# A change to a kernel

A Trainium2 kernel in Tile. Each change is traced through the code before it is run; then its result is given, and at the end why.

## The inputs

From the reference program:

~~~python
D_MODEL = 2048
BATCH = 1
SEQ = 256
DEPTH = 1
HEAD_DIM = 128
N_HEADS_A = 8
N_HEADS_B = 8
MIX_WIDTH = (N_HEADS_A + N_HEADS_B) * HEAD_DIM
KV_RANK = 256
IDX_HEADS = 16
IDX_DIM = 64
TOPK_MAX = 256
N_BUCKETS = 32
MAX_DISTANCE = 128
D_FF = 5632
CONV_WIDTH = 3
Q_BLOCK = 128
EPS = 1e-6
COL_SIZES = (
    N_HEADS_A * HEAD_DIM,
    KV_RANK,
    IDX_HEADS * IDX_DIM,
    IDX_DIM,
    IDX_HEADS,
    N_HEADS_B * HEAD_DIM,
    N_HEADS_B * HEAD_DIM,
    N_HEADS_B * HEAD_DIM,
    N_HEADS_B,
)
D_IN = sum(COL_SIZES)
kernel_name = 'hymba_dsa_fox_convffn_layer'
_drawn_inputs = setup_inputs
def setup_inputs(seed: int = 0) -> dict:
    key = jax.random.key(seed)
    ks = jax.random.split(key, 15)
    f32 = jnp.float32
    n = lambda k, s: jax.random.normal(k, s, f32)
    return {
        'x': n(ks[0], (BATCH, SEQ, D_MODEL)),
        'w_in': n(ks[1], (DEPTH, D_MODEL, D_IN)) * D_MODEL ** -0.5,
        'kv_norm_g': 1.0 + 0.02 * n(ks[2], (DEPTH, KV_RANK)),
        'w_uk': n(ks[3], (DEPTH, N_HEADS_A, HEAD_DIM, KV_RANK)) * KV_RANK ** -0.5,
        'w_uv': n(ks[4], (DEPTH, N_HEADS_A, KV_RANK, HEAD_DIM)) * KV_RANK ** -0.5,
        't5_table': 0.5 * n(ks[5], (N_BUCKETS, N_HEADS_A)),
        'fgate_b': 3.0 + 0.1 * n(ks[6], (DEPTH, N_HEADS_B)),
        'w_o': n(ks[7], (DEPTH, MIX_WIDTH, D_MODEL)) * MIX_WIDTH ** -0.5,
        'norm1_g': 1.0 + 0.02 * n(ks[8], (DEPTH, D_MODEL)),
        'norm2_g': 1.0 + 0.02 * n(ks[9], (DEPTH, D_MODEL)),
        'w_up': n(ks[10], (DEPTH, D_MODEL, 2 * D_FF)) * D_MODEL ** -0.5,
        'conv_w': 0.5 * n(ks[11], (DEPTH, CONV_WIDTH, 2 * D_FF)),
        'conv_b': 0.02 * n(ks[12], (DEPTH, 2 * D_FF)),
        'w_down': n(ks[13], (DEPTH, D_FF, D_MODEL)) * D_FF ** -0.5,
        'final_g': 1.0 + 0.02 * n(ks[14], (D_MODEL,)),
    }
def setup_inputs(seed=0):
    import zlib
    import numpy as np
    out = dict(_drawn_inputs(seed))
    spreads = {}
    factors = {'kv_norm_g': 8.0, 'fgate_b': 35.696, 'norm2_g': 4.828, 'conv_b': 4.455, 'final_g': 7.749}
    for name, (base, spread) in spreads.items():
        noise = np.random.default_rng([zlib.crc32(name.encode()), seed]).standard_normal(out[name].shape)
        drawn = base * np.exp(spread * noise) if base else spread * noise
        out[name] = __import__('jax').numpy.asarray(drawn.astype(out[name].dtype))
    for name, factor in factors.items():
        out[name] = (out[name] * factor).astype(out[name].dtype)
    return out
~~~

## The kernel

This version passes the check below.

~~~python
import math
from contextlib import ExitStack
import numpy as np
import concourse.bass as bass
import concourse.tile as tile
from concourse import mybir
from concourse._compat import with_exitstack
from concourse.masks import make_identity
F32 = mybir.dt.float32
F32R = mybir.dt.float32r
AF = mybir.ActivationFunctionType
ALU = mybir.AluOpType
T = 256
DM = 2048
KT = DM // 128
FF = 5632
FT = FF // 128
EPS = 1e-6
BIG = 1e30
HEADS = 8
NB, MAXD = 32, 128
G1, G2, GF, KVG, FB, CW, CB = 0, 16, 32, 48, 50, 51, 51 + 264
NVEC = CB + 88
NG = CW
SQ, TK, KV, SLE = 3000, 2600, 1500, 0
WARM = 9
SL = 1400
RAW, WB, LOOK = 3, 4, 2
MANUAL = ("PE", "Activation", "DVE", "Pool")
@with_exitstack
def layer(ctx: ExitStack, tc: tile.TileContext, xT: bass.AP, vec: bass.AP, onehot: bass.AP,
          table: bass.AP, win: bass.AP, wkv: bass.AP, wo: bass.AP, wup: bass.AP, wdn: bass.AP,
          out: bass.AP):
    nc = tc.nc
    pe, act, dve, pool = nc.tensor, nc.scalar, nc.vector, nc.gpsimd
    PSUM = bass.MemoryType.PSUM
    const = ctx.enter_context(tc.tile_pool(name="const", bufs=1))
    wpool = ctx.enter_context(tc.tile_pool(name="weights", bufs=1))
    tmp = ctx.enter_context(tc.tile_pool(name="tmp", bufs=2))
    psa = ctx.enter_context(tc.tile_pool(name="psa", bufs=3, space=PSUM))
    psb = ctx.enter_context(tc.tile_pool(name="psb", bufs=5, space=PSUM))
    dram = ctx.enter_context(tc.tile_pool(name="dram", bufs=1, space=bass.MemoryType.DRAM))
    ctx.enter_context(tc.manual_schedule(engines={getattr(mybir.EngineType, e) for e in MANUAL}))
    def f32(ap):
        return ap.bitcast(F32)
    clock = [0.0]
    queue = []
    def step(job):
        try:
            job[0] += next(job[1])
        except StopIteration:
            queue.remove(job)
    def due():
        return min(queue, key=lambda j: j[0])
    def tick(ns):
        clock[0] += ns
        while queue and due()[0] <= clock[0]:
            step(due())
    def advance():
        clock[0] = max(clock[0], due()[0])
        step(due())
    def later(gen, lag=0):
        job = [clock[0] + lag, gen]
        queue.append(job)
        return job
    def finish(*jobs):
        while any(j in queue for j in jobs):
            advance()
    def wait(*jobs):
        while any(j in queue for j in jobs):
            yield 200
    vt = const.tile([128, NVEC], F32, name="vt")
    x_sb = const.tile([128, KT, T], F32, name="x_sb")
    xg = const.tile([128, KT, 2, T], F32R, name="xg")
    ident = const.tile([128, 128], F32, name="ident")
    ones = const.tile([128, 2], F32, name="ones")
    mhalf = const.tile([128, 2], F32, name="mhalf")
    dve.memset(ones, 1.0)
    act.activation(mhalf, ones, AF.Copy, scale=-0.5)
    def split(h, l, src, scale=None, n=T):
        if scale is None:
            act.activation(h, src, AF.Copy)
            yield 250 + n * 0.85
            dve.tensor_sub(l, src, f32(h))
        else:
            act.activation(h, src, AF.Copy, scale=scale)
            yield 250 + n * 0.85
            dve.scalar_tensor_tensor(l, src, scale, f32(h), op0=ALU.mult, op1=ALU.subtract)
        yield 200 + n * 1.1
    class Stream:
        def __init__(self):
            self.loads, self.pieces, self.loaded, self.taken = [], [], 0, 0
            self.ready = {}
        def add(self, src, n, before=None, cuts=None):
            for o in range(0, n, 1024):
                self.pieces.append((len(self.loads), o, min(1024, n - o), before))
            self.loads.append((src, n, cuts))
        def load(self, upto):
            while self.loaded <= min(upto, len(self.loads) - 1):
                src, n, cuts = self.loads[self.loaded]
                raw = wpool.tile([128, 2048], F32, name="raw", bufs=RAW)
                self.loads[self.loaded] = raw
                cuts = cuts or [(0, n, None)]
                for o, e, other in cuts:
                    if other:
                        other()
                    nc.sync.dma_start(raw[:, o:e], src[:, o:e])
                self.loaded += 1
        def prepare(self, i):
            e, o, n, before = self.pieces[i]
            if o == 0:
                self.load(e + RAW - 1)
            wh = wpool.tile([128, 1024], F32R, name="wh", bufs=WB)
            wl = wpool.tile([128, 1024], F32R, name="wl", bufs=WB)
            raw = self.loads[e]
            xs = before(o // 1024) if before else []
            m = 512 if i < 2 else n
            for c in range(0, n, m):
                for k in xs[c // 512:(c + m) // 512]:
                    act.activation(xg[:, k, 0], x_sb[:, k], AF.Copy, scale=vt[:, G1 + k:G1 + k + 1])
                act.activation(wh[:, c:c + m], raw[:, o + c:o + c + m], AF.Copy)
            yield 300 + n * 0.85
            for c in range(0, n, m):
                for k in xs[c // 512:(c + m) // 512]:
                    dve.scalar_tensor_tensor(xg[:, k, 1], x_sb[:, k], vt[:, G1 + k:G1 + k + 1], f32(xg)[:, k, 0],
                                             op0=ALU.mult, op1=ALU.subtract)
                dve.tensor_sub(wl[:, c:c + m], raw[:, o + c:o + c + m], f32(wh)[:, c:c + m])
            self.ready[i] = (wh, wl)
        def take(self):
            i = self.taken
            self.taken += 1
            for n in range(LOOK + 1) if i == 0 else [LOOK]:
                if i + n < len(self.pieces):
                    later(self.prepare(i + n), 0 if i else 1200 * n)
            while i not in self.ready:
                advance()
            return self.ready.pop(i)
    ws = Stream()
    def mac(acc, wh, wl, r, first, last):
        pe.matmul(acc, wh, r, start=first, stop=False, skip_group_check=True)
        pe.matmul(acc[:, 0], wl, r[:, 0], start=False, stop=last, skip_group_check=True)
    def evict(acc, out=None):
        t = tmp.tile([128, T], F32, name="ev_t")
        act.activation(t, acc[:, 1], AF.Copy)
        yield 550
        u = tmp.tile([128, T], F32, name="ev_u", bufs=3) if out is None else out
        dve.tensor_add(u, acc[:, 0], t)
        yield 500
        return u
    def proj(n, rhs):
        acc = psa.tile([128, 2, T], F32, name="acc")
        for k in range(n):
            if k % 8 == 0:
                wh, wl = ws.take()
            c = slice(k % 8 * 128, k % 8 * 128 + 128)
            mac(acc, wh[:, c], wl[:, c], rhs(k), k == 0, k == n - 1)
            tick(325)
        return acc
    def xrhs(k):
        return xg[:, k]
    def square_sums(parts, sqsum, first, last):
        for tt in range(2):
            pe.matmul(parts[tt], sqsum[:, tt * 128:tt * 128 + 128], ones[:, 0:1], start=first, stop=last,
                      skip_group_check=True)
    def sum_banks():
        return [psb.tile([128, 512], F32, name="att")[:, 0:1] for _ in range(2)]
    def token_scale(sqsums, width):
        yield SL
        parts = sum_banks()
        for n, q in enumerate(sqsums):
            square_sums(parts, q, n == 0, n == len(sqsums) - 1)
        yield 700
        r = yield from inverse_root(parts, width)
        return r
    def inverse_root(parts, width):
        v = tmp.tile([128, 2], F32, name="ts_v")
        for tt in range(2):
            dve.tensor_scalar(v[:, tt:tt + 1], parts[tt], 1.0 / width, EPS, op0=ALU.mult, op1=ALU.add)
        yield 200
        r = tmp.tile([128, 2], F32, name="ts_r")
        e = tmp.tile([128, 2], F32, name="ts_e")
        pool.tensor_tensor(r, v, mhalf, op=ALU.pow)
        yield 850
        r2 = tmp.tile([128, 2], F32, name="ts_r2")
        dve.tensor_mul(e, r, r)
        dve.scalar_tensor_tensor(e, v, -0.5, e, op0=ALU.mult, op1=ALU.mult)
        dve.scalar_tensor_tensor(r2, e, 1.5, r, op0=ALU.add, op1=ALU.mult)
        yield 800
        return r2
    def along_free(r):
        yield SL
        ps = psb.tile([128, 512], F32, name="att")
        for tt in range(2):
            pe.matmul(ps[:, tt * 128:tt * 128 + 128], r[:, tt:tt + 1].to_broadcast([128, 128]), ident,
                      start=True, stop=True)
        yield 900
        return ps[:, :T]
    with ExitStack() as mctx:
        mixp = mctx.enter_context(tc.tile_pool(name="mixp", bufs=1))
        mix = mixp.tile([128, 16, 2, T], F32R, name="mix")
        with ExitStack() as actx:
            ap1 = actx.enter_context(tc.tile_pool(name="ap1", bufs=1))
            ap2 = actx.enter_context(tc.tile_pool(name="ap2", bufs=2))
            sq = ap1.tile([128, T], F32, name="sqsum", tag="tm")
            rs1 = ap1.tile([128, 2], F32, name="rs1")
            rb = ap1.tile([128, T], F32, name="rb")
            rbq = ap1.tile([128, T], F32, name="rbq")
            def squares(c):
                s4 = ap1.tile([128, 4, T], F32, name="s4", tag="e0")
                act.activation(s4, x_sb[:, 4 * c:4 * c + 4], AF.Square)
                yield 1200
                p4 = sq if c == 0 else tmp.tile([128, T], F32, name="p4", bufs=1)
                dve.tensor_reduce(p4, s4.rearrange("p k t -> p t k"), axis=mybir.AxisListType.X, op=ALU.add)
                yield 1300
                if c:
                    pool.tensor_add(sq, sq, p4)
                    yield 900
            def norm1():
                yield from wait(*sqjobs)
                r = yield from token_scale([sq], DM)
                dve.tensor_copy(rs1, r)
                ps = yield from along_free(r)
                act.activation(rb, ps, AF.Copy)
                act.activation(rbq, ps, AF.Copy, scale=128.0 ** -0.5)
                yield 900
            sqjobs = []
            def split_x(c):
                def before(n):
                    if n == 1:
                        sqjobs.append(later(squares(c), SQ))
                    return [4 * c + 2 * n, 4 * c + 2 * n + 1]
                return before
            def load_x(a, b):
                def go():
                    if a == 0:
                        nc.sync.dma_start(vt[:, :NG], vec[:, :NG])
                    nc.sync.dma_start(x_sb[:, a:b], xT[:, a:b])
                return go
            ws.add(win[0], 2048, split_x(0), [(0, 512, load_x(0, 1)), (512, 1024, load_x(1, 2)), (1024, 1536, load_x(2, 4)),
                                         (1536, 2048, None)])
            for c in range(1, 4):
                ws.add(win[c], 2048, split_x(c), [(0, 1024, load_x(4 * c, 4 * c + 2)),
                                                     (1024, 2048, load_x(4 * c + 2, 4 * c + 4))])
            for n in range(4, 35):
                if n == 33:
                    ws.add(wkv[0], 1024)
                ws.add(win[n], 2048)
            for pr in range(4):
                ws.add(win[35 + 2 * pr], 2048)
                if pr < 3:
                    ws.add(wkv[pr + 1], 1024)
                ws.add(win[36 + 2 * pr], 2048)
            for n in range(16):
                ws.add(wo[n], 2048)
            for n in range(88):
                ws.add(wup[n], 2048)
            for n in range(16):
                for c in (0, 2048, 4096):
                    m = min(2048, FF - c)
                    ws.add(wdn[n][:, c:c + m], m)
            ws.load(1)
            nc.sync.dma_start(vt[:, NG:], vec[:, NG:])
            make_identity(nc, ident)
            accs = [psa.tile([128, 2, T], F32, name="acc") for _ in range(3)]
            accs.append(psb.tile([128, 2, T], F32, name="att"))
            s = ap1.tile([128, T], F32, name="s")
            kx = ap1.tile([128, 2, 2, T], F32R, name="kx")
            sm = ap1.tile([128, T], F32, name="sm")
            tm = ap1.tile([128, 2, 128], F32, name="tm", tag="tm")
            tn = ap1.tile([128, 2, 8], F32, name="tn")
            nhl = ap1.tile([128, 2, T], F32R, name="nhl")
            dve.memset(f32(nhl), 0.0)
            identr = ap1.tile([128, 192], F32R, name="identr")
            pool.memset(f32(identr), 0.0)
            act.activation(identr[:, 64:192], ident, AF.Copy)
            warm = psb.tile([128, 512], F32, name="att")
            for _ in range(WARM):
                pe.matmul(warm, nhl[:, 0, :128], nhl.rearrange("p a t -> p (a t)"), start=True, stop=True)
            pool.memset(f32(kx), 0.0)
            pool.memset(sm, 0.0)
            def per_token():
                yield SL
                ps = psb.tile([128, 512], F32, name="att")
                for tt in range(2):
                    pe.transpose(ps[:, tt * 128:tt * 128 + 128], sm[:, tt * 128:tt * 128 + 128], ident)
                yield 700
                return ps[:, :256].rearrange("p (a c) -> p a c", a=2)
            def index_keys(acc):
                yield from evict(acc, s)
                yield from wait(n1)
                dve.tensor_mul(s, s, rb)
                yield 500
                dve.scalar_tensor_tensor(sm[64:80], s[64:80], 1.0 / 32.0, rb[64:80], op0=ALU.mult, op1=ALU.mult)
                yield from split(kx[0:64, 0, 0], kx[0:64, 1, 0], s[0:64])
                ps = yield from per_token()
                act.activation(tm, ps, AF.Copy)
                ps = psb.tile([128, 512], F32, name="att")
                pe.matmul(ps, identr[:, 0:128], kx[:, :, 0], start=True, stop=True)
                yield 700
                act.activation(kx[64:128, :, 1], ps[64:128].rearrange("p (a t) -> p a t", a=2), AF.Copy)
                yield 700
            def gates():
                yield from wait(mj)
                G = slice(96, 104)
                gw = ap1.tile([128, 5, T], F32, name="gw", tag="e0")
                z, ab, y, y2, pl = (gw[G, n] for n in range(5))
                e = ab
                P1, P2 = 1000, 900
                pool.tensor_scalar(z, s[G], vt[G, FB:FB + 1], None, op0=ALU.add)
                yield P1
                pool.tensor_scalar(y, z, -1.0, None, op0=ALU.mult)
                yield P1
                dve.tensor_tensor(ab, z, y, op=ALU.min)
                yield P2
                act.activation(e, ab, AF.Exp)
                yield 600
                pool.tensor_scalar(y2, e, 2.0, None, op0=ALU.add)
                yield P1
                dve.reciprocal(y, y2)
                yield 2500
                pool.tensor_mul(y, y, e)
                yield P2
                pool.tensor_mul(y2, y, y)
                yield P2
                pool.tensor_scalar(pl, y2, 2.0 / 17, 2.0 / 15, op0=ALU.mult, op1=ALU.add)
                yield P1
                for n in (13, 11, 9, 7, 5, 3, 1):
                    pool.tensor_mul(pl, pl, y2)
                    yield P2
                    pool.tensor_scalar(pl, pl, 2.0 / n, None, op0=ALU.add)
                    yield P1
                pool.tensor_mul(pl, pl, y)
                yield P2
                pool.tensor_scalar(z, z, -1.0, 0.0, op0=ALU.mult, op1=ALU.max)
                yield P1
                pool.tensor_add(pl, pl, z)
                pool.memset(ab, 1.0)
                yield P1
                dve.tensor_tensor_scan(sm[G], ab, pl, 0.0, ALU.mult, ALU.add)
                yield 900
                yield from split(nhl[:, 0], nhl[:, 1], sm)
                ps = yield from per_token()
                act.activation(tn, ps[:, :, 96:104], AF.Copy)
                yield 600
            av = ap1.tile([128, 4, T], F32, name="av", tag="e1")
            csq = [av[:, 2 + rt] for rt in range(2)]
            cT = ap1.tile([128, 2, 2, T], F32R, name="cT")
            def latent_half(rt, acc):
                yield from evict(acc, av[:, rt])
                yield from wait(n1)
                dve.tensor_mul(av[:, rt], av[:, rt], rb)
                yield 500
                act.activation(csq[rt], av[:, rt], AF.Square)
                yield 550
            def latent():
                yield from wait(*lj)
                r = yield from token_scale(csq, 256)
                rc = yield from along_free(r)
                for rt in range(2):
                    dve.scalar_tensor_tensor(av[:, rt], av[:, rt], vt[:, KVG + rt:KVG + rt + 1], rc,
                                             op0=ALU.mult, op1=ALU.mult)
                    yield 500
                for rt in range(2):
                    yield from split(cT[:, rt, 0], cT[:, rt, 1], av[:, rt])
            tdd = dram.tile([128, HEADS * 384], F32, name="tdd")
            td1 = dram.tile([HEADS, 384], F32, name="td1")
            def t5():
                oh = ap2.tile([NB, 384], F32, name="oh", tag="p")
                nc.sync.dma_start(oh, onehot)
                tb = ap2.tile([NB, HEADS], F32, name="tb", tag="st")
                nc.sync.dma_start(tb, table)
                yield 10000
                ps = psb.tile([128, 512], F32, name="att")
                pe.matmul(ps[:HEADS, :384], tb, oh, start=True, stop=True)
                yield 1000
                td = ap2.tile([HEADS, 384], F32, name="td", tag="p")
                act.activation(td, ps[:HEADS, :384], AF.Copy)
                yield 1000
                nc.sync.dma_start(td1, td)
                nc.sync.dma_start(tdd, bass.AP(tensor=td1.tensor, offset=td1.offset,
                                               ap=[[0, 128], [1, HEADS * 384]]))
            sc = ap1.tile([128, 384], F32, name="sc")
            def causal(t, fill):
                v = t[:, 128:384].rearrange("p (b j) -> p b j", b=2)
                pool.affine_select(v, v, pattern=[[0, 2], [-1, 128]], compare_op=ALU.is_ge, fill=fill,
                                   base=0, channel_multiplier=1)
            def query(acc, scale, box):
                u = None if scale is None else ap2.tile([128, T], F32, name="qf", bufs=3)
                u = yield from evict(acc, u)
                if scale is not None:
                    pool.tensor_mul(u, u, scale)
                    yield 850
                q = ap2.tile([128, 2, T], F32R, name="qk", bufs=4)
                yield from split(q[:, 0], q[:, 1], u)
                box += [q, u]
            def index_scores(i, acc):
                box = []
                yield from query(acc, None, box)
                qi = box[0]
                yield from wait(mj)
                if i:
                    yield from wait(ij[i - 1])
                yield SL
                for tt in (1, 0):
                    nk = 128 + 128 * tt
                    d = psb.tile([128, 512], F32, name="att")
                    dv = d[:, :2 * nk].rearrange("p (a k) -> p a k", a=2)
                    ts = slice(tt * 128, tt * 128 + 128)
                    pe.matmul(dv, qi[:, 0, ts], kx[:, 0, :, :nk], start=True, stop=False)
                    pe.matmul(dv, qi[:, 0, ts], kx[:, 1, :, :nk], start=False, stop=False)
                    pe.matmul(dv, qi[:, 1, ts], kx[:, 0, :, :nk], start=False, stop=True)
                    yield 300 + 2.7 * nk
                    rl = ap2.tile([128, 512], F32, name="rl", tag="kk", bufs=4)
                    act.activation(rl[:, :2 * nk], d[:, :2 * nk], AF.Relu)
                    yield 350 + 1.7 * nk
                    o = sc[:, 0:256] if tt else sc[:, 256:384]
                    for a in range(2):
                        w = tm[:, tt, 64 + 2 * i + a:65 + 2 * i + a]
                        r = rl[:, a * nk:a * nk + nk]
                        if i == 0 and a == 0:
                            dve.tensor_scalar(o, r, w, None, op0=ALU.mult)
                        else:
                            dve.scalar_tensor_tensor(o, r, w, o, op0=ALU.mult, op1=ALU.add)
            wk = ap1.tile([128, 384], F32, name="wk")
            m8 = ap1.tile([128, 16], F32, name="m8")
            mb = wk
            def topk():
                yield from wait(*ij)
                yield 800
                causal(sc, -3e38)
                yield 1000
                for r in range(8):
                    for tt in (1, 0):
                        c = slice(0, 256) if tt else slice(256, 384)
                        src = wk if r else sc
                        dve.max(m8[:, tt * 8:tt * 8 + 8], src[:, c])
                        dve.match_replace(wk[:, c], m8[:, tt * 8:tt * 8 + 8], src[:, c], -3e38)
                        yield TK
                dve.tensor_tensor(mb, wk, sc, op=ALU.is_equal)
                dve.tensor_scalar(mb, mb, -BIG, None, op0=ALU.mult)
            def head(q, k, comb, v, col, slot, slack):
                (q, qf), (k, kf), (v, vf) = q, k, v
                yield slack
                lg = psb.tile([128, 512], F32, name="att")
                pe.matmul(lg[:, 0:128], qf[:, 0:128], kf[:, 0:128], start=True, stop=True)
                o = lg[:, T:2 * T]
                pe.matmul(o, q[:, 0, 128:], k[:, 0], start=True, stop=False)
                pe.matmul(o, q[:, 0, 128:], k[:, 1], start=False, stop=False)
                pe.matmul(o, q[:, 1, 128:], k[:, 0], start=False, stop=True)
                yield 900
                p = ap2.tile([128, 384], F32, name="p")
                st = ap2.tile([128, 8], F32, name="st")
                parts = ((0, 256, 256, 0), (1, 0, 128, 256))
                for i, o, n, w in parts:
                    dve.tensor_tensor_reduce(out=p[:, w:w + n], in0=lg[:, o:o + n], in1=comb[:, w:w + n],
                                             op0=ALU.add, op1=ALU.min, scale=-1.0, scalar=3e38,
                                             accum_out=st[:, i:i + 1])
                yield 500
                for i, o, n, w in parts:
                    act.activation(p[:, w:w + n], p[:, w:w + n], AF.Exp, bias=st[:, i:i + 1], scale=-1.0,
                                   accum_out=st[:, 2 + i:3 + i])
                yield 1150
                dve.reciprocal(st[:, 4:6], st[:, 2:4])
                dve.tensor_scalar(p[:, 0:256], p[:, 0:256], st[:, 4:5], None, op0=ALU.mult)
                dve.tensor_scalar(p[:, 256:384], p[:, 256:384], st[:, 5:6], None, op0=ALU.mult)
                yield 900 + slack
                tp = psb.tile([128, 512], F32, name="att")
                for dst, s_ in ((0, 256), (128, 0), (256, 128)):
                    pe.transpose(tp[:, dst:dst + 128], p[:, s_:s_ + 128], ident)
                yield 950
                pt = ap1.tile([128, 2, 256], F32R, name="pt", tag=f"e{slot % 2}")
                ptf = ap2.tile([128, 128], F32, name="ptf")
                act.activation(pt[:, 0], tp[:, :256], AF.Copy)
                act.activation(ptf, tp[:, 256:384], AF.Copy)
                yield 500
                dve.tensor_sub(pt[:, 1], tp[:, :256], f32(pt)[:, 0])
                yield 500 + slack
                o = psb.tile([128, 512], F32, name="att")
                c = slice(col, col + 128)
                for n, (a, b) in enumerate(((0, 0), (0, 1), (1, 0))):
                    pe.matmul(o[:, :T], v[:, a, c], pt[:, b], start=(n == 0), stop=False, skip_group_check=True)
                pe.matmul(o[:, 128:T], vf[:, c], ptf, start=False, stop=True, skip_group_check=True)
                yield 900
                yield from split(mix[:, slot, 0], mix[:, slot, 1], o[:, :T])
            def keys_values(wh, wl, box):
                wh, wl = (w.rearrange("p (a m c) -> p a m c", a=2, m=2) for w in (wh, wl))
                os_ = []
                for hh in range(2):
                    c = slice(hh * 128, hh * 128 + 128)
                    o = psb.tile([128, 512], F32, name="att")
                    n = 0
                    for rt in range(2):
                        for w, b in ((wh, 0), (wh, 1), (wl, 0)):
                            pe.matmul(o[:, :T], w[:, 0, rt, c], cT[:, rt, b], start=(n == 0), stop=(n == 5))
                            n += 1
                    yield 900
                    t = ap2.tile([128, 2, T], F32R, name="kk", tag="kk", bufs=4)
                    tf = ap2.tile([128, 128], F32, name="kf", bufs=4)
                    box.append((t, tf))
                    yield from split(t[:, 0], t[:, 1], o[:, :T])
                    act.activation(tf, o[:, :128], AF.Copy)
                o = psb.tile([128, 512], F32, name="att")
                for tt in range(2):
                    ts = slice(tt * 128, tt * 128 + 128)
                    n = 0
                    for rt in range(2):
                        for w, b in ((wh, 0), (wh, 1), (wl, 0)):
                            pe.matmul(o[:, tt * T:tt * T + T], cT[:, rt, b, ts], w[:, 1, rt, :],
                                      start=(n == 0), stop=(n == 5))
                            n += 1
                yield 1600
                v = ap2.tile([128, 2, 256], F32R, name="v")
                vf = ap2.tile([128, 256], F32, name="vf")
                box.append((v, vf))
                act.activation(vf, o[:, T:], AF.Copy)
                yield from split(v[:, 0], v[:, 1], o[:, :T])
            later(t5(), 6000)
            for c in range(4):
                if c < 3:
                    for n in range(2):
                        wh, wl = ws.take()
                        for j in range(2):
                            for f in range(4):
                                w = slice((4 * j + f) * 128, (4 * j + f) * 128 + 128)
                                k = 4 * c + 2 * n + j
                                mac(accs[f], wh[:, w], wl[:, w], xg[:, k], k == 0, False)
                                tick(325)
                else:
                    p = [ws.take(), ws.take()]
                    n1 = later(norm1())
                    for f, js in ((0, (0, 1)), (1, (0, 1)), (0, (2, 3)), (1, (2, 3)), (2, range(4)), (3, range(4))):
                        for j in js:
                            wh, wl = p[j // 2]
                            w = slice((j % 2 * 4 + f) * 128, (j % 2 * 4 + f) * 128 + 128)
                            mac(accs[f], wh[:, w], wl[:, w], xg[:, 12 + j], False, j == 3)
                            tick(325)
                        if 3 not in js:
                            continue
                        if f == 0:
                            mj = later(index_keys(accs[0]))
                            later(gates(), 1000)
                        elif f == 3:
                            ij = [later(index_scores(0, accs[3]))]
                        else:
                            lj = (lj if f == 2 else []) + [later(latent_half(f - 1, accs[f]))]
            lat = later(latent(), 1000)
            for i in range(1, 8):
                ij.append(later(index_scores(i, proj(KT, xrhs))))
            tk = later(topk())
            def values(accs, v):
                act.activation(v[1], accs[1][:, 0], AF.Copy, scale=rs1[:, 1:2])
                yield from split(v[0][:, 0], v[0][:, 1], accs[0][:, 0], rs1[:, 0:1])
            def decay(cb, h):
                nk = psb.tile([128, 512], F32, name="att")
                sel = identr[:, 160 + h:161 + h].to_broadcast([128, 128])
                pe.matmul(nk[:, :T], sel, nhl[:, 0], start=True, stop=False)
                pe.matmul(nk[:, :T], sel, nhl[:, 1], start=False, stop=True)
                yield 500
                for tt, w, n in ((1, 0, 256), (0, 256, 128)):
                    dve.tensor_scalar(cb[:, w:w + n], nk[:, :n], tn[:, tt, h:h + 1], None, op0=ALU.subtract)
                yield 800
                causal(cb, -BIG)
            def head_b(acc, qbox, qjob, cb, djob, v, vjob, col, slot):
                box = []
                yield from query(acc, rb, box)
                yield from wait(qjob, djob, vjob)
                yield from head(qbox, box, cb, v, col, slot, SL)
            for pr in range(4):
                accs = [psa.tile([128, 2, T], F32, name="acc") for _ in range(2)]
                for k in range(KT):
                    if k % 4 == 0:
                        wh, wl = ws.take()
                    c = slice(k % 4 * 256, k % 4 * 256 + 256)
                    for tt in range(2):
                        ts = slice(tt * 128, tt * 128 + 128)
                        a = accs[tt][:, 0]
                        pe.matmul(a, xg[:, k, 0, ts], wh[:, c], start=(k == 0), stop=False)
                        pe.matmul(a, xg[:, k, 0, ts], wl[:, c], start=False, stop=False)
                        pe.matmul(a, xg[:, k, 1, ts], wh[:, c], start=False, stop=(k == KT - 1))
                        tick(327)
                v = (ap2.tile([128, 2, 256], F32R, name="v"), ap2.tile([128, 256], F32, name="vf"))
                vjob = later(values(accs, v))
                for hh in range(2):
                    h = 2 * pr + hh
                    cb = ap2.tile([128, 384], F32, name="comb")
                    djob = later(decay(cb, h), 1000)
                    if h == 7:
                        finish(lat)
                        kv = []
                        kvjob = later(keys_values(*ws.take(), kv), KV)
                    acc = proj(KT, xrhs)
                    qbox = []
                    qjob = later(query(acc, rbq, qbox))
                    acc = proj(KT, xrhs)
                    later(head_b(acc, qbox, qjob, cb, djob, v, vjob, hh * 128, h))
            def bias(cb, h):
                for w, n, j in ((0, 256, 0), (256, 128, 128)):
                    nc.sync.dma_start(cb[:, w:w + n], bass.AP(
                        tensor=tdd.tensor, offset=tdd.offset + h * 384 + 127 + j, ap=[[HEADS * 384 - 1, 128], [1, n]]))
                yield 4000
                pool.tensor_add(cb, cb, mb)
            def head_a(acc, cb, bjob, kv, kvjob, hh, slot):
                box = []
                yield from query(acc, rbq, box)
                yield from wait(bjob, kvjob)
                yield from head(box, kv[hh], cb, kv[2], hh * 128, slot, SL if slot < 14 else SLE)
            finish(tk)
            jobs = []
            for pr in range(4):
                for hh in range(2):
                    h = 2 * pr + hh
                    cb = ap2.tile([128, 384], F32, name="comb")
                    bjob = later(bias(cb, h))
                    acc = proj(KT, xrhs)
                    jobs.append(later(head_a(acc, cb, bjob, kv, kvjob, hh, 8 + h)))
                    if hh == 0 and pr < 3:
                        kv2 = []
                        kvjob2 = later(keys_values(*ws.take(), kv2), 2500)
                kv, kvjob = kv2, kvjob2
            wo_accs = [psa.tile([128, 2, T], F32, name="acc") for _ in range(2)]
            last = []
            for o in range(2):
                for k in range(14):
                    if k % 8 == 0:
                        wh, wl = ws.take()
                    c = slice(k % 8 * 128, k % 8 * 128 + 128)
                    if k > 7:
                        finish(jobs[k - 8])
                    mac(wo_accs[o], wh[:, c], wl[:, c], mix[:, k], k == 0, False)
                    tick(325)
                last.append((wh, wl))
            for k in (14, 15):
                finish(jobs[k - 8])
                for o, (wh, wl) in enumerate(last):
                    c = slice((k - 8) * 128, (k - 7) * 128)
                    mac(wo_accs[o], wh[:, c], wl[:, c], mix[:, k], False, k == 15)
                    tick(325)
        ssq = const.tile([128, T], F32, name="ssq")
        def residual(o, acc, up):
            u = yield from evict(acc)
            x = x_sb[:, o]
            dve.tensor_add(x, x, u)
            yield 500
            if up:
                yield from split(xg[:, o, 0], xg[:, o, 1], x, vt[:, G2 + o:G2 + o + 1])
            q = tmp.tile([128, T], F32, name="p4", bufs=1)
            act.activation(ssq if o == 0 else q, x, AF.Square)
            yield 550
            if o:
                pool.tensor_add(ssq, ssq, q)
                yield 850
            if not up:
                dve.tensor_scalar(x, x, vt[:, GF + o:GF + o + 1], None, op0=ALU.mult)
        xj = [later(residual(o, wo_accs[o], True), 200 * o) for o in range(2)]
        for o in range(2, 16):
            xj.append(later(residual(o, proj(KT, lambda k: mix[:, k]), True)))
    with ExitStack() as fctx:
        fp = fctx.enter_context(tc.tile_pool(name="fp", bufs=1))
        fw = fctx.enter_context(tc.tile_pool(name="fw", bufs=2))
        rb2 = fp.tile([128, T], F32, name="rb2")
        def norm2():
            yield from wait(*xj)
            r = yield from token_scale([ssq], DM)
            ps = yield from along_free(r)
            act.activation(rb2, ps, AF.Copy)
            yield 550
        n2 = later(norm2())
        g = fp.tile([128, FT, 2, T], F32R, name="g")
        us = [fp.tile([128, T + 2], F32, name=f"us{n}") for n in range(2)]
        for u in us:
            pool.memset(u[:, 0:2], 0.0)
        def conv(f, acc, gate):
            s_ = yield from evict(acc)
            yield from wait(n2)
            u = us[f % 2]
            pool.tensor_mul(u[:, 2:], s_, rb2)
            yield 850
            c = fw.tile([128, T], F32, name=f"conv{f % 2}", bufs=2 - f % 2)
            act.activation(c, u[:, 2:], AF.Identity, scale=vt[:, CW + 3 * f + 2:CW + 3 * f + 3],
                           bias=vt[:, CB + f:CB + f + 1])
            yield 550
            for j in (1, 0):
                dve.scalar_tensor_tensor(c, u[:, j:j + T], vt[:, CW + 3 * f + j:CW + 3 * f + j + 1], c,
                                         op0=ALU.mult, op1=ALU.add)
            yield 900
            if gate is None:
                act.activation(c, c, AF.Silu)
                yield 550
                boxes[f].append(c)
            else:
                gj, gbox = gate
                yield from wait(gj)
                pool.tensor_mul(c, gbox[0], c)
                yield 850
                yield from split(g[:, f // 2, 0], g[:, f // 2, 1], c)
        boxes = {}
        gj = []
        def hrhs(k):
            finish(xj[k])
            return xg[:, k]
        for i in range(FT):
            boxes[2 * i] = []
            gate = later(conv(2 * i, proj(KT, hrhs), None))
            gj.append(later(conv(2 * i + 1, proj(KT, hrhs), (gate, boxes[2 * i]))))
        def grhs(k):
            finish(gj[k])
            return g[:, k]
        oj = []
        for o in range(15):
            oj.append(later(residual(o, proj(FT, grhs), False)))
        acc = psa.tile([128, 2, T], F32, name="acc")[:, 0]
        for k in range(FT):
            if k % 8 == 0:
                wh, wl = ws.take()
            w = slice(k % 8 * 128, k % 8 * 128 + 128)
            pe.matmul(acc, wh[:, w], g[:, k, 0], start=(k == 0), stop=False)
            pe.matmul(acc, wh[:, w], g[:, k, 1], start=False, stop=False)
            pe.matmul(acc, wl[:, w], g[:, k, 0], start=False, stop=(k == FT - 1))
            tick(327)
            if k == FT - 8:
                finish(*oj)
                parts = sum_banks()
                square_sums(parts, ssq, True, False)
        x = x_sb[:, 15]
        dve.tensor_add(x, acc, x)
        q = tmp.tile([128, T], F32, name="p4", bufs=1)
        dve.tensor_mul(q, x, x)
        square_sums(parts, q, False, True)
        box = []
        def norm3():
            r = yield from inverse_root(parts, DM)
            ps = yield from along_free(r)
            box.append(ps)
        n3 = later(norm3())
        dve.tensor_scalar(x, x, vt[:, GF + 15:GF + 16], None, op0=ALU.mult)
        finish(n3)
        rb3 = box[0]
        for a, b in ((0, 1), (1, 2), (2, 4), (4, 8), (8, 12), (12, 16)):
            dve.tensor_tensor(x_sb[:, a:b], rb3[:, None, :].to_broadcast([128, b - a, T]), x_sb[:, a:b], op=ALU.mult)
            nc.sync.dma_start(out[:, a:b], x_sb[:, a:b])
def _bucket(n):
    n = np.asarray(n)
    ex = NB // 2
    nf = np.maximum(n, 1).astype(np.float32)
    large = ex + (np.log(nf / np.float32(ex)) / np.float32(math.log(MAXD / ex))
                  * np.float32(NB - ex)).astype(np.int32)
    return np.where(n < ex, n, np.minimum(large, NB - 1))
def _layout(i):
    f = lambda n: np.asarray(i[n])
    asc = np.ascontiguousarray
    def tiles(w, n):
        k, c = w.shape
        return asc(w.reshape(k // 128, 128, c // n, n).transpose(2, 1, 0, 3).reshape(c // n, 128, k // 128 * n))
    def cols(v):
        return v.reshape(-1, 128).T
    w = f("w_in")[0]
    cut = np.cumsum([1024, 256, 1024, 64, 16, 1024, 1024, 1024])
    aq, akv, aiq, aik, aiw, bq, bk, bv, bf = np.split(w, cut, axis=1)
    misc = np.zeros((DM, 128), np.float32)
    misc[:, 0:64], misc[:, 64:80], misc[:, 96:104] = aik, aiw, bf
    bqt, bkt = tiles(bq, 128), tiles(bk, 128)
    bvt = tiles(bv, 256).reshape(4, 128, 2, 2048).transpose(0, 2, 1, 3)
    aiqt = tiles(aiq, 128)
    first = np.concatenate([tiles(misc, 128), tiles(akv, 128), aiqt[:1]])
    first = first.reshape(4, 128, 4, 4, 128).transpose(2, 1, 3, 0, 4).reshape(4, 128, 2048)
    parts = [first, aiqt[1:]]
    for p in range(4):
        parts += [bvt[p], bqt[2 * p:2 * p + 1], bkt[2 * p:2 * p + 1], bqt[2 * p + 1:2 * p + 2], bkt[2 * p + 1:2 * p + 2]]
    parts.append(tiles(aq, 128))
    win = asc(np.concatenate(parts))
    uk = f("w_uk")[0].reshape(4, 2, 128, 2, 128).transpose(0, 4, 3, 1, 2)
    uv = f("w_uv")[0].reshape(4, 2, 2, 128, 128).transpose(0, 3, 2, 1, 4)
    wkv = asc(np.stack([uk, uv], axis=2).reshape(4, 128, 1024))
    wo = f("w_o")[0]
    wo = tiles(np.concatenate([wo[1024:], wo[:1024]]), 128)
    def pairs(a):
        s = a.shape[:-1]
        return np.swapaxes(a.reshape(s + (2, FT, 128)), -3, -2).reshape(s + (2 * FF,))
    wup = tiles(pairs(f("w_up")[0]), 128)
    wdn = tiles(f("w_down")[0], 128)
    vec = np.zeros((128, NVEC), np.float32)
    vec[:, G1:G1 + 16], vec[:, G2:G2 + 16], vec[:, GF:GF + 16] = (
        cols(f("norm1_g")[0]), cols(f("norm2_g")[0]), cols(f("final_g")))
    vec[:, KVG:KVG + 2] = cols(f("kv_norm_g")[0])
    vec[96:104, FB] = f("fgate_b")[0]
    vec[:, CW:CW + 264] = pairs(f("conv_w")[0]).reshape(3, 88, 128).transpose(2, 1, 0).reshape(128, 264)
    vec[:, CB:CB + 88] = cols(pairs(f("conv_b")[0]))
    dist = np.maximum(255 - np.arange(384), 0)
    onehot = (np.arange(NB)[:, None] == _bucket(dist)[None]).astype(np.float32)
    xT = asc(f("x")[0].T.reshape(KT, 128, T).transpose(1, 0, 2))
    return {"xT": xT, "vec": vec, "onehot": onehot, "table": asc(f("t5_table")), "win": win, "wkv": wkv,
            "wo": wo, "wup": wup, "wdn": wdn}
def kernel(**inputs):
    import concourse.bacc as _bacc
    import concourse.tile as _tile
    from concourse.bass_utils import run_bass_kernel_spmd as _run
    arrays = _layout(inputs)
    nc = _bacc.Bacc("TRN2", target_bir_lowering=False, num_devices=1)
    args = [nc.dram_tensor(n, a.shape, mybir.dt.from_np(a.dtype), kind="ExternalInput").ap()
            for n, a in arrays.items()]
    args.append(nc.dram_tensor("out", (128, KT, T), F32, kind="ExternalOutput").ap())
    with _tile.TileContext(nc) as tc:
        layer(tc, *args)
    r = _run(nc, [arrays], core_ids=[0])
    got = r.results[0]["out"]
    return np.ascontiguousarray(got.transpose(2, 1, 0).reshape(1, T, DM))
~~~

## The check

Each version is built for the chip and then run in the instruction-level simulator with its race detector on. The run must end, and the outputs must be finite and agree with the reference within bounds. A version can fail by a data race, a semaphore race, a deadlock, NaN or inf, wrong values, a read of memory that it has not written, or a refusal by the build. The simulator fills memory that was never written with NaN and refuses most reads of bytes that still belong to an earlier tile. Tile gives a tile its slot at its first write; tiles of one tag take their slots in the order in which the code first writes them, while other ready work may be reordered; a deadlock over slots is found when the kernel is built. The race detector takes semaphore waits and drains, with what follows from them, as order. Queue order serves between TensorE's matmuls and transposes, except in the row-tile case below; on another engine it does not order a compute instruction's write after an earlier compute instruction's read, whatever the distance. It also counts as data races, when nothing orders them, two engines on one PSUM bank and 32-partition quadrant, reads included; two matmuls from different row tiles of one tiling mode into one bank and quadrant; and two Pool instructions in which different Q7 cores both read or both write the same 16 partitions, the cores being counted from each operand's start partition. A wait on an engine's compute instruction covers its earlier compute instructions. Most reads of SBUF or PSUM bytes last written under another tensor's name are refused, padding included.

## Change 1, to the kernel above

~~~diff
--- before.py
+++ after.py
@@ -675,7 +675,7 @@
             u = us[f % 2]
             pool.tensor_mul(u[:, 2:], s_, rb2)
             yield 850
-            c = fw.tile([128, T], F32, name=f"conv{f % 2}", bufs=2 - f % 2)
+            c = fw.tile([128, T], F32, name=f"conv{f % 2}", tag=f"conv{f % 2}", bufs=2 - f % 2)
             act.activation(c, u[:, 2:], AF.Identity, scale=vt[:, CW + 3 * f + 2:CW + 3 * f + 3],
                            bias=vt[:, CB + f:CB + f + 1])
             yield 550
@@ -708,6 +708,10 @@
         oj = []
         for o in range(15):
             oj.append(later(residual(o, proj(FT, grhs), False)))
+        gb = fw.tile([128, 512], mybir.dt.bfloat16, name="gb", tag="conv0", bufs=2)
+        act.activation(gb, f32(g)[:, 0:2].rearrange("p k a t -> p (k a t)")[:, 0:512], AF.Copy)
+        zz = fw.tile([128, 256], F32R, name="zz", tag="conv1", bufs=1)
+        dve.memset(f32(zz), 0.0)
         acc = psa.tile([128, 2, T], F32, name="acc")[:, 0]
         for k in range(FT):
             if k % 8 == 0:
@@ -735,6 +739,15 @@
         dve.tensor_scalar(x, x, vt[:, GF + 15:GF + 16], None, op0=ALU.mult)
         finish(n3)
         rb3 = box[0]
+        spare = psb.tile([128, 512], F32, name="att")
+        for j in range(6):
+            pe.matmul(spare, wh[:, j * 128:j * 128 + 128], g[:, j], start=True, stop=True)
+        for j in range(6):
+            pe.matmul(spare, gb[:, 0:128], gb, start=True, stop=True)
+        for j in range(6):
+            pe.matmul(spare[:, :256], wh[:, j * 128:j * 128 + 128], zz, start=True, stop=True)
+        for j in range(6):
+            pe.matmul(spare, wh[:, j * 128:j * 128 + 128], xg[:, j], start=True, stop=True)
         for a, b in ((0, 1), (1, 2), (2, 4), (4, 8), (8, 12), (12, 16)):
             dve.tensor_tensor(x_sb[:, a:b], rb3[:, None, :].to_broadcast([128, b - a, T]), x_sb[:, a:b], op=ALU.mult)
             nc.sync.dma_start(out[:, a:b], x_sb[:, a:b])
~~~

### Trace

1. The diff, hunk by hunk.
- Hunk 1: the `c` tile in `conv` gains `tag=f"conv{f % 2}"`; pool `fw`, `conv0` with 2 slots, `conv1` with 1, shape [128, 256] F32.
- Hunk 2: new tile `gb` ([128, 512] bf16, tag `conv0`), written by ScalarE from `g`; new tile `zz` ([128, 256] F32R, tag `conv1`), zeroed by VectorE through `f32(zz)`.
- Hunk 3: new PSUM tile `spare` (name `att`, pool `psb`, 5 slots), 24 matmuls into it reading `wh`, `g`, `gb`, `zz`, `xg`, placed before the output loop.

2. Hunk 1. The tag defaults to the tile's name, and the names were already `conv0` and `conv1`. For f = 0: tag `conv0`, `bufs=2 - 0` = 2. For f = 1: `conv1`, bufs 1. For f = 87: `conv1`, bufs 1. The new tiles state `bufs=2` for `conv0` and `bufs=1` for `conv1`, matching these counts.

3. Space. `c` is 256 × 4 = 1024 bytes per partition. `gb` is 512 × 2 = 1024 bytes. `zz` is 256 × 4 = 1024 bytes. Slots are sized to the largest tile of a tag, so `fw` stays at 3 × 1024 bytes. `spare` is 512 × 4 = 2048 bytes, one bank, inside the five existing `att` slots; PSUM stays at 3 + 5 = 8 banks.

4. Is `gb` first written before the last tiles of `conv0`, and can it get a slot? `proj(FT, grhs)` for o = 0 calls `finish(gj[k])` for k = 0 to 43. Each odd job runs `yield from wait(gj)` on its gate, so all 88 `conv` jobs are written out before the `gb` line. The last gate tiles are f = 84 and f = 86; each is last read by `pool.tensor_mul(c, gbox[0], c)` in f = 85 and f = 87. `gb` takes the slot that f = 84 frees, and that reader depends on nothing traced later. `zz` takes the single `conv1` slot after f = 87's `split(g[:, 43, 0], g[:, 43, 1], c)`. No later tile asks for either tag, so holding them to the end blocks nobody.

5. The read that fills `gb`. `f32(g)[:, 0:2]` is [128, 2, 2, 256]; the rearrange merges k, a, t with steps 512, 256, 1 into 1024 contiguous elements, and `[:, 0:512]` is `g[:, 0, 0]` followed by `g[:, 0, 1]`. Both halves were written under the name `g` by `split` for f = 1. The output is [128, 512] bf16 in SBUF, start aligned, fully written. The neighbours on ScalarE are the `evict` copy of residual 13 or earlier work before it and `prepare` copies into `wh` after it; none touches `gb`, and the read of `g` is tracked against writers long finished. Finite values of `g` convert to finite bf16, which has the exponent range of fp32.

6. The memset of `zz`. `dve.memset(f32(zz), 0.0)` covers all 128 × 256 elements under the name `zz`, so the later read finds neither stale `c` bytes nor unwritten ones. The tile stays typed F32R for the matmul; the same form, `dve.memset(f32(nhl), 0.0)` followed by `pe.matmul(warm, nhl[:, 0, :128], ...)`, is printed in the first phase with memset as the only writer at that point. Any rule on who may produce F32R operands is not printed, and the Trainium skill does not say.

7. What is `wh` at hunk 3, and how much of it is written? The last `wdn` tile is added in three loads: m = 2048, 2048 and `min(2048, 5632 - 4096)` = 1536. Pieces: 1024, 1024, 1024, 1024, 1024, 512. The final loop takes at k = 0, 8, 16, 24, 32, 40: six takes, agreeing with the six pieces. The take at k = 40 returns the piece with n = 512. Its own use is k = 40 to 43, `w` = 0:128 up to 384:512.

8. The writer of that piece. `wh = wpool.tile([128, 1024], F32R, name="wh", bufs=WB)` is allocated 1024 wide. In `prepare`, `m = 512 if i < 2 else n` gives m = 512, the loop `for c in range(0, n, m)` runs once with c = 0, and `act.activation(wh[:, c:c + m], raw[:, o + c:o + c + m], AF.Copy)` writes columns 0:512. No other line writes this tile. Columns 512:1024 of the slot hold what the previous owner, an earlier 1024-wide `wh` piece of the four-slot tag, left there.

9. The first new loop, `pe.matmul(spare, wh[:, j * 128:j * 128 + 128], g[:, j], ...)`:
- j = 0: columns 0:128, written.
- j = 1: 128:256, written.
- j = 3: 384:512, written, the last such block.
- j = 4: 512:640, inside the tile's shape but never written by this tile.
- j = 5: 640:768, likewise.
The slice is in bounds, so the shape gives the build nothing to refuse. At run time the stationary operand at j = 4 covers bytes that still belong to an earlier tile, and the simulator refuses such a read. This holds on every schedule, since no instruction anywhere writes those columns for this tile. The third and fourth loops repeat the same read at j = 4 and 5.

10. Could that read show first as a race? The earlier owner's writer and readers all precede its release, and this tile's first write waits for that release; the matmul at j = 4 waits on the ScalarE write of columns 0:512 through the k = 40 matmuls ahead of it in TensorE's queue. The old write is thereby ordered before the read, leaving ownership as the complaint.

11. The slot for `spare`. Live `att` tiles at the end: the two `parts` banks, last read by `inverse_root`'s `dve.tensor_scalar`, and `ps` from `along_free`, held as `rb3` until the output loop. Three of five at most, so `spare` gets a fourth. Two live tiles have different banks, so VectorE reading `rb3` while TensorE writes `spare` is on separate banks. `finish(*oj)` at k = 36 has emptied the residual jobs, and `finish(n3)` has traced the `along_free` matmuls ahead of these on TensorE, so no cycle forms.

12. Remaining operands. `g[:, j]` and `xg[:, j]` are [128, 2, 256], 512 moving columns into a 512-column output, one bank as the Trainium skill's "PSUM — Partial Sum Buffer" requires. The moving operand is three-dimensional against a flat output; `pe.matmul(ps, identr[:, 0:128], kx[:, :, 0], ...)` shows [128, 2, 256] into a flat [128, 512] `ps`. `gb[:, 0:128]` with `gb` is bf16 by bf16 into fp32. `spare[:, :256]` matches `zz` at 256 columns. `xg[:, 0..5]` was fully written by `residual` with `up` true. Each matmul has `start=True, stop=True`, all use 128 rows, and the Trainium skill's "TensorE: Matmul & The Clock Gate" states that matmuls start and end in program order. `spare` has no reader, so `out` does not depend on it.

13. Weighing. Tags, slots, space and banks close. One fault is certain: the fifth matmul of the first new loop reads `wh[:, 512:640]`, which the 512-wide last piece never wrote. A build refusal would come earlier, over a new operand or a tile with no reader, but no printed line shows one. The added work leaves the real output path intact, so it is extra load and not a stub. The forecast is a refused read of another tile's bytes near the end of the run.

Verdict before the run: it reads memory that it has not written, or goes out of bounds (chance of passing: 5 in 100).

### Result

The version read memory that it had not written, or went out of bounds.

~~~text
RuntimeError: Attempt to read data for sbuf tensor wh_11158 (id: 1626) accessed memory that's potentially conflicting with
  - wh_11047 (line 113, id: 1613)
~~~

## Trying a fix

Steps 8 and 9 found this fault. In the message, `wh_11158` (id 1626) is the 512-wide last piece that the new matmuls read; `wh_11047` (line 113, id 1613) is the earlier owner of the unwritten columns. All three loops over `wh` need blocks 0 to 3 only.

~~~diff
--- before.py
+++ after.py
@@ -742,11 +742,11 @@
         spare = psb.tile([128, 512], F32, name="att")
         for j in range(6):
-            pe.matmul(spare, wh[:, j * 128:j * 128 + 128], g[:, j], start=True, stop=True)
+            pe.matmul(spare, wh[:, j % 4 * 128:j % 4 * 128 + 128], g[:, j], start=True, stop=True)
         for j in range(6):
             pe.matmul(spare, gb[:, 0:128], gb, start=True, stop=True)
         for j in range(6):
-            pe.matmul(spare[:, :256], wh[:, j * 128:j * 128 + 128], zz, start=True, stop=True)
+            pe.matmul(spare[:, :256], wh[:, j % 4 * 128:j % 4 * 128 + 128], zz, start=True, stop=True)
         for j in range(6):
-            pe.matmul(spare, wh[:, j * 128:j * 128 + 128], xg[:, j], start=True, stop=True)
+            pe.matmul(spare, wh[:, j % 4 * 128:j % 4 * 128 + 128], xg[:, j], start=True, stop=True)
         for a, b in ((0, 1), (1, 2), (2, 4), (4, 8), (8, 12), (12, 16)):
             dve.tensor_tensor(x_sb[:, a:b], rb3[:, None, :].to_broadcast([128, b - a, T]), x_sb[:, a:b], op=ALU.mult)
~~~

With `j % 4` the stationary blocks end at column 512, exactly what `prepare` wrote for the last piece, and all 24 matmuls with their moving operands stay. No tile, slot or bank is added. The later loops over `gb`, `zz` and `xg` may not have run yet, so a second fault could sit there; their operands are fully written and `spare` has its own bank, so a pass is likely. Chance of passing: 92 in 100.

The patched version passed the check.

The pass confirms that with the three slices kept to blocks 0 to 3 the build and the simulator accept all 24 matmuls, `gb`, `zz` and `spare`; the patched version was not run on a chip. The patch cures the read itself and adds no order. It gives up only the two blocks that were never written: j = 4 and 5 reuse blocks 0 and 1. The three edits were tested together, none alone.

## Why change 1 failed

The rule is the simulator's, as the check states it: most reads of bytes that still belong to an earlier tile are refused, and the matmul's read of `wh` is one of them. A slice within a tile's shape gives no cover where the tile has not been written. Before the change the last piece was read only at k = 40 to 43, where `k % 8` is 0 to 3, so the reads stayed within columns 0:512. By the code a chip's output would be unharmed, since `spare` has no reader (not run on a chip).

The trace in hindsight. Steps 7 to 9 decided it, and they hold. Step 5 names the wrong neighbours on ScalarE for the copy into `gb`: the copy just before it is the one in `prepare` that the take at k = 40 of o = 14 starts, and the copy just after it is the `evict` copy of residual 14. None of these touches `gb`, so the step's conclusion stands. Step 6 rested on a precedent in the passing code and left open whether a memset may fill an F32R operand; step 13 left a build refusal open. The patched version keeps `gb`, `zz` and `spare` unchanged and passes, so the build and the simulator accept them, with nothing settled for the chip. Step 10's question of what would show first is settled too: the message reports a conflict of tiles, not a race. The repeats that step 9 named in the third and fourth loops are repaired in the same way, and the pass shows no second fault behind the first.

To carry over. When added code reuses a tile variable left over from a loop, find which piece it holds on the last trip and compare the columns its writer filled with the columns now read. The allocated shape bounds the slice, not what was written.
